# A change to a kernel

A Trainium2 kernel in Tile for eight cores. Each change is traced through the code before it is run; then its result is given, and at the end why.

## The inputs

From the reference program:

~~~python
D_MODEL = 2048
BATCH = 1
SEQ = 256
DEPTH = 1
D_MIX = D_MODEL
D_FOX = D_MIX // 2
D_HGRN = D_MIX - D_FOX
FOX_HEADS = 8
FOX_HEAD_DIM = D_FOX // FOX_HEADS
HGRN_EXPAND = 128
HGRN_HEADS = D_HGRN // HGRN_EXPAND
HGRN_DV = D_HGRN // HGRN_HEADS
D_FF = 5632
CONV_WIDTH = 3
PLE_DIM = 256
Q_BLOCK = 128
CHUNK = 64
EPS = 1e-6
OFF_FOX_K = D_FOX
OFF_FOX_V = 2 * D_FOX
OFF_FOX_F = 3 * D_FOX
OFF_HG_Q = OFF_FOX_F + FOX_HEADS
OFF_HG_F = OFF_HG_Q + D_HGRN
OFF_HG_I = OFF_HG_F + D_HGRN
OFF_HG_G = OFF_HG_I + D_HGRN
N_IN = OFF_HG_G + D_HGRN
kernel_name = 'fox_hgrn2_parallel_hybrid_block'
_drawn_inputs = setup_float32
def setup_float32(seed: int = 0) -> dict:
    key = jax.random.key(0)
    ks = jax.random.split(key, 20)
    f32 = jnp.float32
    def nrm(k, shape, fan_in):
        return jax.random.normal(k, shape, f32) * fan_in ** -0.5
    def gain(k, shape):
        return 1.0 + 0.01 * jax.random.normal(k, shape, f32)
    return {
        'x': jax.random.normal(ks[0], (BATCH, SEQ, D_MODEL), f32),
        'p': jax.random.normal(ks[1], (DEPTH, BATCH, SEQ, PLE_DIM), f32),
        'g_mix_pre': gain(ks[2], (DEPTH, D_MODEL)),
        'w_in': nrm(ks[3], (DEPTH, D_MODEL, N_IN), D_MODEL),
        'b_fox_f': jax.random.uniform(ks[4], (DEPTH, FOX_HEADS), f32, minval=1.0, maxval=4.0),
        'w_hgrn_lb': 0.1 * jax.random.normal(ks[5], (DEPTH, D_HGRN), f32),
        'g_hgrn_out': gain(ks[6], (DEPTH, HGRN_DV)),
        'w_out': nrm(ks[7], (DEPTH, D_MIX, D_MODEL), D_MIX),
        'g_mix_post': gain(ks[8], (DEPTH, D_MODEL)),
        'g_ffn_pre': gain(ks[9], (DEPTH, D_MODEL)),
        'w_up': nrm(ks[10], (DEPTH, D_MODEL, 2 * D_FF), D_MODEL),
        'conv_w': nrm(ks[11], (DEPTH, CONV_WIDTH, 2 * D_FF), CONV_WIDTH),
        'conv_b': 0.01 * jax.random.normal(ks[12], (DEPTH, 2 * D_FF), f32),
        'w_down': nrm(ks[13], (DEPTH, D_FF, D_MODEL), D_FF),
        'g_ffn_post': gain(ks[14], (DEPTH, D_MODEL)),
        'g_ple_in': gain(ks[15], (DEPTH, D_MODEL)),
        'w_ple_gate': nrm(ks[16], (DEPTH, D_MODEL, D_MODEL), D_MODEL),
        'w_ple_proj': nrm(ks[17], (DEPTH, PLE_DIM, D_MODEL), PLE_DIM),
        'g_ple_post': gain(ks[18], (DEPTH, D_MODEL)),
    }
def setup_float32(seed=0):
    import zlib
    import numpy as np
    out = dict(_drawn_inputs(seed))
    spreads = {}
    factors = {'g_mix_pre': 3.495,
     'g_hgrn_out': 34.377,
     'g_mix_post': 35.768,
     'g_ffn_pre': 40.4,
     'conv_b': 41.867,
     'g_ffn_post': 184.293,
     'g_ple_in': 175.018,
     'g_ple_post': 200.0}
    for name, (base, spread) in spreads.items():
        noise = np.random.default_rng([zlib.crc32(name.encode()), seed]).standard_normal(out[name].shape)
        drawn = base * np.exp(spread * noise) if base else spread * noise
        out[name] = __import__('jax').numpy.asarray(drawn.astype(out[name].dtype))
    for name, factor in factors.items():
        out[name] = (out[name] * factor).astype(out[name].dtype)
    return out
def setup_inputs():
    return {k: jnp.asarray(v).astype(jnp.bfloat16) for k, v in setup_float32(0).items()}
~~~

## The kernel

This version passes the check below.

~~~python
import numpy as np
import concourse.bass as bass
from concourse import mybir
from concourse.libnrt import PhysicalAddress, get_dma_mask_from_physical, logical_to_physical_core_id
ACTF = mybir.ActivationFunctionType
ALU = mybir.AluOpType
AX = mybir.AxisListType
BF = mybir.dt.bfloat16
HF = mybir.dt.float16
F32 = mybir.dt.float32
EPS = 1e-6
D = 2048
G8 = [list(range(8))]
HS = (64, 32, 16, 8, 4, 2, 1)
def input_shard_spec():
    a = ("core_a", "core_b", "hbm")
    c = ("hbm", "core_a", "core_b")
    return {
        "x": (None, None, "hbm"),
        "w_in": (None, "hbm", None),
        "g_mix_pre": (None, "hbm"),
        "w_out": (None, None, c),
        "w_down": (None, a, None),
        "w_ple_gate": (None, None, c),
        "w_ple_proj": (None, None, c),
        "g_mix_post": (None, c),
        "g_ffn_pre": (None, c),
        "g_ffn_post": (None, c),
        "g_ple_in": (None, c),
        "g_ple_post": (None, c),
    }
def _constants():
    t = np.arange(128)
    s = t[:, None]
    cols = [s > t]
    for h in HS:
        mid = t - t % (2 * h) + h - 1
        lower = (t % (2 * h)) < h
        cols.append(np.where(lower, (s > t) & (s <= mid), (s > mid) & (s <= t)))
    cols.append(s <= t)
    s32, t32 = np.arange(128)[:, None] % 32, np.arange(32)[None, :]
    for h in HS[2:]:
        same = (s32 // (2 * h)) == (t32 // (2 * h))
        cols.append(same & (s32 % (2 * h) < h) & (t32 % (2 * h) >= h))
    cols.append(s32 == t32)
    cols.append(np.where(s < t, -1e30, 0.0))
    return np.concatenate(cols, axis=1).astype(mybir.dt.np(BF))
def kernel(tc, ins, outs):
    nc = tc.nc
    pid = nc.sync.partition_id()
    E = mybir.EngineType
    with (
        tc.sbuf_pool(name="sb", bufs=1) as sb,
        tc.sbuf_pool(name="wk", bufs=2) as wk,
        tc.psum_pool(name="ps", bufs=1) as pp,
        tc.manual_schedule(engines={E.PE, E.Activation, E.DVE, E.Pool, E.SP}),
    ):
        _body(tc, nc, ins, outs, pid, sb, wk, pp)
def _body(tc, nc, ins, outs, pid, sb, wk, pp):
    act, vec, pool, pe, sp = nc.scalar, nc.vector, nc.gpsimd, nc.tensor, nc.sync
    share = {"fs00": "Yh0", "fs01": "Yf0", "fs10": "Yh1", "fs11": "Yf1", "fr00": "w_k", "fr01": "w_hg",
             "fr10": "w_v", "fr11": "x", "HP0": "w_hf", "HP1": "w_hq", "OT0": "EK", "OT1": "EQ", "HG": "EB",  "w_mx": "hT",
             "w_g": "w_o", "aT0": "prod", "uc0": "cst", "cb0": "snd0", "cb1": "snd1", "cb2": "snd2",
             "mg_m0": "r_hf", "mg_m1": "r_hq", "h_m0": "gg", "h_m1": "ge", "mg_f0": "r_k", "mg_f1": "r_hg",
             "h_f0": "r_v", "h_f1": "r_if", "t_z0": "gs", "t_z1": "ro", "u_z0": "r_q", "u_z1": "rB", "z0": "zt", "z1": "ab",
             "t_q": "t_hq", "t_k": "t_hq", "t_hg": "t_hq"}
    def S(name, shape, dt=BF):
        return sb.tile(shape, dt, name=name, tag=share.get(name, name))
    def W(name, shape, dt=BF):
        return wk.tile(shape, dt, name=name)
    def P(bank, name, shape, dt=F32):
        return pp.tile(shape, dt, name=name, tag=f"b{bank}")
    def mm(out, lhsT, rhs, start, stop):
        return pe.matmul(out, lhsT, rhs, start=start, stop=stop, skip_group_check=True)
    def after(inst, other):
        tc.add_manual_dep(inst.ins, other.ins.name,
                          mybir.DependencyInfo(mybir.DependencyClass.Sync, mybir.DependencyReason.DATA),
                          reason="placed by hand")
    slot_of = [(j % 4) * 2 + j // 4 for j in range(8)]
    epst = S("epst", [128, 1], F32)
    vec.memset(epst[:], EPS)
    def rsqrt(out, ssum, n):
        act.activation(out, ssum, ACTF.Ln, scale=1.0 / n, bias=epst[:])
        act.activation(out, out, ACTF.Exp, scale=-0.5)
    pair = pid // 2
    x = S("x", [128, 2, 1024])
    xsrc = ins["x"][0].rearrange("(a p) f -> p a f", p=128)
    for a in range(2):
        act.dma_start(out=x[:, a, :], in_=xsrc[:, a, :])
    act.preload_act_table_set("natural_log_exp_and_others")
    gv = S("gv", [13, 128])
    sp.dma_start(out=gv[0:8, :], in_=ins["g_mix_pre"][0].rearrange("(k f) -> k f", f=128))
    const = nc.inline_tensor(_constants(), name="mix_consts")
    cst = S("cst", list(const.shape))
    c_seg = cst[:, 0:1024]
    c_pre = cst[:, 1024:1152]
    c_msk = cst[:, 1152:1344]
    c_cau = cst[:, 1344:1472]
    win = ins["w_in"][0].rearrange("(kt p) n -> p kt n", p=128)
    def load_in(name, off, gate=None, n=256):
        t = S(name, [128, 8, n])
        d = sp.dma_start(out=t[:, :, 0:256], in_=win[:, :, bass.ds(pair * 256 + off, 256)])
        if gate is not None:
            after(d, gate)
        return t
    w_hf = load_in("w_hf", 4104)
    w_hq = load_in("w_hq", 3080)
    mine = {e: e.partition_id() % 2 for e in (act, vec)}
    other = {e: (e.partition_id() + 1) % 2 for e in (act, vec)}
    ident = S("ident", [128, 128])
    pool.memset(ident[:], 1.0)
    pool.affine_select(ident[:], ident[:], pattern=[[1, 128]], base=0, channel_multiplier=-1,
                       compare_op=ALU.is_equal, fill=0.0)
    identf = S("identf", [128, 128], F32)
    pool.tensor_copy(identf[:], ident[:])
    identh = S("identh", [128, 128], HF)
    pool.tensor_copy(identh[:], ident[:])
    onec = S("onec", [128, 256])
    pool.memset(onec[:], 1.0)
    c_one = onec[:, 0:128]
    onef = S("onef", [128, 128], F32)
    pool.memset(onef[:], 1.0)
    def warm(bank, n):
        pw = P(bank, "pwarm", [128, 256])
        for _ in range(n):
            mm(pw[:], c_one, onec[:], True, True)
    AT = S("AT", [128, 2, 128], HF)
    pool.memset(AT[:], 0.0)
    Yh = [S(f"Yh{b}", [128, 8, 128], HF) for b in range(2)]
    Yf = [S(f"Yf{b}", [128, 8, 128], HF) for b in range(2)]
    STm = [S(f"STm{b}", [128, 8, 3], F32) for b in range(2)]
    H = [S(f"H{b}", [128, 8, 256], HF) for b in range(2)]
    fs = [[S(f"fs{b}{p}", [128, 8, 128]) for p in range(2)] for b in range(2)]
    def gather(cc, sem, dst, src):
        inc = cc.remote_dma_broadcast_einops(dst, src, remote_sem=sem, repeat="R p f -> S p R f")
        cc.wait_inc(sem, inc, acquire=[dst])
    names = ("ss", "hf", "hq", "if", "q", "k", "hg", "v")
    width = {"ss": 2, "if": 258}
    recv = {n: S("r_" + n, [128, width.get(n, 256)], F32) for n in names}
    flat = [t[:] for t in Yh + Yf] + [STm[0][:], STm[1][:], H[0][:], H[1][:]] + [recv[n][:] for n in names]
    with tc.collective(replica_groups=G8, shared_outs=flat, sems=len(flat)) as cc:
        def sendbuf(n):
            w = width.get(n, 256)
            return sb.tile([128, w], F32, name="s_" + n, tag=f"snd{names.index(n) % 3}")
        def swap(n, src):
            sem = cc.sems[8 + names.index(n)]
            for arm in tc.SwitchCoreId([mybir.EngineType.Pool], n=128):
                dst = logical_to_physical_core_id(arm.logical ^ 1, arm.node_id_4, trn_type="TRN2")
                pa = PhysicalAddress.from_phys(dst)
                cc.remote_dma(recv[n][:], src[:], remote_sem=sem, pid=pa.pnc, routing_id=pa.rid,
                              dma_engine_mask=get_dma_mask_from_physical(arm.pa.phys, dst))
            cc.wait_inc(sem, 16, acquire=[recv[n][:]])
        ss = S("ss", [128, 2, 2], F32)
        s0 = S("s0", [128, 2], F32)
        rx = S("rx", [128, 2], F32)
        warm(5, 9)
        pg = P(6, "pg", [128, 8], BF)
        pe.transpose(pg[:], gv[0:8, :], ident[0:8, 0:8])
        gT = S("gT", [128, 8], F32)
        hT_ = S("hT", [128, 8, 256], HF)
        hT = [hT_[:, k, :] for k in range(8)]
        ptx = [P(g, f"ptx{g}", [128, 4, 128], BF) for g in range(4)]
        def evac(g):
            a, k0 = g // 2, 4 * (g % 2)
            o = hT_[:, k0 : k0 + 4, 128 * a : 128 * a + 128]
            if g != 1:
                vec.tensor_tensor(o, ptx[g][:], gT[:, k0 : k0 + 4].unsqueeze(2).to_broadcast([128, 4, 128]), ALU.mult)
            else:
                for k in range(4):
                    act.activation(o[:, k, :], ptx[g][:, k, :], ACTF.Copy, scale=gT[:, k0 + k : k0 + k + 1])
        for a in range(2):
            for kt in range(8):
                pe.transpose(ptx[2 * a + kt // 4][:, kt % 4, :], x[:, a, 128 * kt : 128 * kt + 128], ident[:])
        def square(a):
            ja = S(f"ja{a}", [128, 512])
            jv = S(f"jv{a}", [128, 512])
            act.activation(ja[:], x[:, a, 0:512], ACTF.Square, accum_out=ss[:, a, 0:1])
            return vec.scalar_tensor_tensor(jv[:], x[:, a, 512:1024], 1.0, x[:, a, 512:1024], ALU.mult, ALU.mult,
                                            accum_out=ss[:, a, 1:2])
        sq = square(0)
        vec.tensor_copy(gT[:], pg[:])
        evac(0)
        evac(1)
        evac(2)
        evac(3)
        square(1)
        sso = sendbuf("ss")
        vec.tensor_tensor(sso[:], ss[:, :, 0], ss[:, :, 1], ALU.add)
        swap("ss", sso)
        w_if = load_in("w_if", 5128, sq, 258)
        def tokmajor(bank, name, w, hook=None):
            ps = P(bank, name, [128, 2, 256])
            for b in range(2):
                if b and hook:
                    hook()
                for kt in range(8):
                    m = mm(ps[:, b, :], hT[kt][:, 128 * b : 128 * b + 128], w[:, kt, 0:256], b == 0 and kt == 0, kt == 7)
            return ps, m
        def featmajor(bank, name, w):
            ps = P(bank, name, [128, 2, 256])
            for h in range(2):
                for kt in range(8):
                    m = mm(ps[:, h, :], w[:, kt, 128 * h : 128 * h + 128], hT[kt], h == 0 and kt == 0, kt == 7)
            return ps, m
        def tok(ps, e, which, b=None):
            c = bass.ds(which[e] * 128, 128)
            return ps[:, :, c] if b is None else ps[:, b, c]
        def send_feat(n, ps):
            o = sendbuf(n)
            act.copy(o[:].unsqueeze(1), ps[:, bass.ds(other[act], 1), :])
            swap(n, o)
        def sum_feat(n, ps):
            t = S(f"t_{n}", [128, 256], F32)
            vec.tensor_tensor(t[:].unsqueeze(1), ps[:, bass.ds(mine[vec], 1), :], recv[n][:].unsqueeze(1), ALU.add)
            return t
        pz, m_hf = tokmajor(4, "pz_hf", w_hf)
        d = sp.dma_start(out=w_if[:, :, 256:258], in_=win[:, :, bass.ds(pair * 2 + 3072, 2)])
        after(d, m_hf)
        for i, n in enumerate(("g_ffn_pre", "g_ple_in")):
            d = sp.dma_start(out=gv[8 + 2 * i : 10 + 2 * i, :], in_=ins[n][0].rearrange("(k f) -> k f", f=128))
            after(d, m_hf)
        d = sp.dma_start(out=gv[12:13, :], in_=ins["g_hgrn_out"][0:1, :])
        after(d, m_hf)
        bfox = S("bfox", [128, 1])
        d = sp.dma_start(out=bfox[:], in_=ins["b_fox_f"][0:1, bass.ds(pid, 1)].to_broadcast([128, 1]))
        after(d, m_hf)
        d = sp.dma_start(out=cst[:], in_=const[:, :])
        after(d, m_hf)
        w_q = load_in("w_q", 0, m_hf)
        s_hf = sendbuf("hf")
        act.copy(s_hf[:].rearrange("p (b c) -> p b c", b=2), tok(pz, act, other))
        swap("hf", s_hf)
        vec.tensor_tensor(s0[:], sso[:], recv["ss"][:], ALU.add)
        rsqrt(rx[:], s0[:], D)
        diag = S("diag", [128, 2, 128], F32)
        for a in range(2):
            vec.tensor_scalar(diag[:, a, :], ident[:], rx[:, a : a + 1], None, ALU.mult)
        ps_hq, m_hq = featmajor(7, "ps_hq", w_hq)
        send_feat("hq", ps_hq)
        prB = P(6, "prB", [128, 2, 128])
        for a in range(2):
            m_rb = mm(prB[:, a, :], onef[:], diag[:, a, :], True, True)
        w_k = load_in("w_k", 1024, m_rb)
        rB = S("rB", [128, 256], F32)
        zt = S("zt", [128, 2, 128], F32)
        ab = S("ab", [128, 2, 128], F32)
        zm = S("zm", [128, 2, 128], F32)
        lf = S("lf", [128, 2, 128], HF)
        kk = S("kk", [128, 2, 128], HF)
        vec.tensor_tensor(zt[:], tok(pz, vec, mine), recv["hf"][:].rearrange("p (b c) -> p b c", b=2), ALU.add)
        for b in range(2):
            vec.tensor_scalar(zt[:, b], zt[:, b], rx[:, b : b + 1], None, ALU.mult)
        act.activation(ab[:], zt[:], ACTF.Abs)
        act.activation(ab[:], ab[:], ACTF.Exp, scale=-1.0)
        act.activation(ab[:], ab[:], ACTF.Ln, bias=1.0)
        vec.tensor_scalar(zm[:], zt[:], 0.0, -1.0, ALU.max, ALU.mult)
        vec.tensor_copy(rB[:], prB[:].rearrange("p a t -> p (a t)"))
        pz_if, _ = tokmajor(5, "pz_if", w_if)
        pf = P(0, "pf", [128, 2, 2])
        for b in range(2):
            for kt in range(8):
                m_if = mm(pf[:, b, :], hT[kt][:, 128 * b : 128 * b + 128], w_if[:, kt, 256:258], b == 0 and kt == 0, kt == 7)
        w_hg = load_in("w_hg", 6152, m_if)
        s_if = sendbuf("if")
        vec.scalar_tensor_tensor(lf[:], zt[:], 0.0, ab[:], ALU.min, ALU.subtract)
        vec.tensor_tensor(zm[:], zm[:], ab[:], ALU.subtract)
        zf = S("zf", [128, 2, 1], F32)
        vec.tensor_copy(s_if[:, 256:258].unsqueeze(2), pf[:, :, bass.ds(other[vec], 1)])
        vec.tensor_copy(zf[:], pf[:, :, bass.ds(mine[vec], 1)])
        act.activation(kk[:], zm[:], ACTF.Exp)
        qT = S("qT", [128, 2, 128], HF)
        t_hq = sum_feat("hq", ps_hq)
        vec.tensor_tensor(qT[:].rearrange("p b t -> p (b t)"), t_hq[:], rB[:], ALU.mult)
        s_i = s_if[:, 0:256].rearrange("p (b c) -> p b c", b=2)
        for b in range(2):
            act.activation(s_i[:, b], tok(pz_if, act, other, b), ACTF.Copy, scale=rx[:, b : b + 1])
        swap("if", s_if)
        EB = S("EB", [128, 2, 8, 128], HF)
        for b in range(2):
            for c in range(2):
                pD = P(2 * b + c, f"pD{b}{c}", [128, 512])
                if b == 1 and c == 0:
                    mm(pD[:, 0:128], lf[:, b, :], c_pre, True, True)
                    mm(pD[:, 128:512], lf[:, b, :], c_seg[:, 128:512], True, True)
                else:
                    mm(pD[:], lf[:, b, :], c_seg[:, 512 * c : 512 * c + 512], True, True)
                act.activation(EB[:, b, 4 * c : 4 * c + 4, :].rearrange("p l t -> p (l t)"), pD[:], ACTF.Exp)
        pkT = P(4, "pkT", [128, 2, 128], HF)
        for b in range(2):
            pe.transpose(pkT[:, b, :], kk[:, b, :], identh[:])
        kT = S("kT", [128, 2, 128], HF)
        vec.tensor_copy(kT[:], pkT[:])
        ps_q, m_q = featmajor(6, "ps_q", w_q)
        w_v = load_in("w_v", 2048, m_q)
        send_feat("q", ps_q)
        ps_k, m_k = featmajor(7, "ps_k", w_k)
        w_o = S("w_o", [128, 16, 256])
        osrc = ins["w_out"][0].rearrange("(kt p) n -> p kt n", p=128)
        def load_o(gate, q):
            d = sp.dma_start(out=w_o[:, 8 * q : 8 * q + 8, :], in_=osrc[:, 8 * q : 8 * q + 8, :])
            after(d, gate)
        load_o(m_k, 0)
        send_feat("k", ps_k)
        EK = S("EK", [128, 2, 8, 128], HF)
        EQ = S("EQ", [128, 2, 8, 128], HF)
        def products(e, b, c, which=(0, 1)):
            for dst, src, skip in [((EK, kT, 1), (EQ, qT, 0))[i] for i in which]:
                l0 = 1 if c == 0 and b == skip else 4 * c
                l1 = 4 * c + 4
                e.tensor_tensor(dst[:, b, l0:l1, :], EB[:, b, l0:l1, :],
                                src[:, b, :].unsqueeze(1).to_broadcast([128, l1 - l0, 128]), ALU.mult)
        ps_hg, m_hg = featmajor(4, "ps_hg", w_hg)
        products(vec, 0, 0)
        products(vec, 0, 1)
        fa = S("fa", [128, 2], F32)
        lff = S("lff", [128, 2], HF)
        zf_ = zf[:, :, 0]
        bfx = S("bfx", [128, 1], F32)
        vec.tensor_copy(bfx[:], bfox[:])
        vec.tensor_tensor(zf_, zf_, recv["if"][:, 256:258], ALU.add)
        for b in range(2):
            vec.tensor_scalar(zf[:, b, :], zf[:, b, :], rx[:, b : b + 1], bfx[:], ALU.mult, ALU.add)
        act.activation(fa[:], zf_, ACTF.Abs)
        act.activation(fa[:], fa[:], ACTF.Exp, scale=-1.0)
        act.activation(fa[:], fa[:], ACTF.Ln, bias=1.0)
        products(vec, 1, 0)
        products(vec, 1, 1)
        send_feat("hg", ps_hg)
        load_o(m_hg, 1)
        t_q = sum_feat("q", ps_q)
        fq = S("fq", [128, 256], HF)
        vec.scalar_tensor_tensor(fq[:], t_q[:], float(128 ** -0.5), rB[:], ALU.mult, ALU.mult)
        vec.tensor_scalar(zf_, zf_, 0.0, -1.0, ALU.min, ALU.mult)
        vec.tensor_tensor(lff[:], zf_, fa[:], ALU.add)
        fk = S("fk", [128, 256], HF)
        t_k = sum_feat("k", ps_k)
        vec.tensor_tensor(fk[:], t_k[:], rB[:], ALU.mult)
        iv = S("iv", [128, 2, 128], HF)
        r_i = recv["if"][:, 0:256].rearrange("p (b c) -> p b c", b=2)
        for b in range(2):
            vec.scalar_tensor_tensor(iv[:, b], tok(pz_if, vec, mine, b), rx[:, b : b + 1], r_i[:, b], ALU.mult, ALU.add)
        pAd = P(1, "pAd", [128, 2, 6, 32])
        for b in range(2):
            for g in range(4):
                sl = slice(32 * g, 32 * g + 32)
                mm(pAd[sl, b, 5, :], kT[:, b, sl], qT[:, b, sl], True, True)
                for l in range(5):
                    mm(pAd[sl, b, l, :], EK[:, b, 3 + l, sl], EQ[:, b, 3 + l, sl], True, True)
        pA = P(0, "pA", [128, 3, 128])
        for b in range(2):
            mm(pA[0:64, 1 + b, 64:128], EK[:, b, 1, 0:64], EQ[:, b, 1, 64:128], True, True)
            mm(pA[0:32, 1 + b, 32:64], EK[:, b, 2, 0:32], EQ[:, b, 2, 32:64], True, True)
            mm(pA[64:96, 1 + b, 96:128], EK[:, b, 2, 64:96], EQ[:, b, 2, 96:128], True, True)
        m_sc = mm(pA[:, 0, :], EK[:, 0, 0, :], EQ[:, 1, 0, :], True, True)
        prod = S("prod", [128, 2, 192], F32)
        red = S("red", [128, 2, 32], F32)
        vec.tensor_tensor(prod[:], pAd[:].rearrange("p b l t -> p b (l t)"),
                          c_msk.unsqueeze(1).to_broadcast([128, 2, 192]), ALU.mult)
        vec.tensor_reduce(red[:], prod[:].rearrange("p b (l t) -> p b t l", l=6), AX.X, ALU.add)
        A01 = S("A01", [128, 128], HF)
        act.copy(AT[0:64, :, 64:128], pA[0:64, 1:3, 64:128])
        act.copy(AT[0:32, :, 32:64], pA[0:32, 1:3, 32:64])
        act.copy(AT[64:96, :, 96:128], pA[64:96, 1:3, 96:128])
        act.copy(A01[:], pA[:, 0, :])
        for g in range(4):
            sl = slice(32 * g, 32 * g + 32)
            (act.copy if g == 1 else vec.tensor_copy)(AT[sl, :, 32 * g : 32 * g + 32], red[sl, :, :])
        pS = P(3, "pS", [128, 384])
        bc = lambda b: lff[:, b : b + 1].to_broadcast([128, 128])
        mm(pS[:, 0:128], bc(0), c_pre, True, False)
        mm(pS[:, 128:256], bc(0), c_pre, False, False)
        mm(pS[:, 256:384], bc(0), c_one, False, False)
        mm(pS[:, 256:384], bc(1), c_pre, False, False)
        mm(pS[:, 0:128], ident[:], c_cau, False, False)
        m_s = mm(pS[:, 256:384], ident[:], c_cau, False, False)
        mm(pS[:, 0:128], fq[:, 0:128], fk[:, 0:128], False, True)
        mm(pS[:, 128:384], fq[:, 128:256], fk[:], False, True)
        t_hg = sum_feat("hg", ps_hg)
        gg = S("gg", [128, 256], F32)
        ge = S("ge", [128, 256], F32)
        vec.tensor_tensor(gg[:], t_hg[:], rB[:], ALU.mult)
        nmx = S("nmx", [128, 2], F32)
        sm = S("sm", [128, 2], F32)
        Pr = S("Pr", [128, 384], HF)
        rng = (slice(0, 128), slice(128, 384))
        for b in range(2):
            vec.tensor_reduce(nmx[:, b : b + 1], pS[:, rng[b]], AX.X, ALU.max, negate=True)
        act.activation(ge[:], gg[:], ACTF.Abs)
        act.activation(ge[:], ge[:], ACTF.Exp, scale=-1.0)
        act.activation(ge[:], ge[:], ACTF.Ln, bias=1.0)
        for b in range(2):
            act.activation(Pr[:, rng[b]], pS[:, rng[b]], ACTF.Exp, bias=nmx[:, b : b + 1], accum_out=sm[:, b : b + 1])
        pO = P(0, "pO", [128, 2, 128])
        pg2 = P(6, "pg2", [128, 13], BF)
        def hook():
            mm(pO[:, 0, :], iv[:, 0, :], AT[:, 0, :], True, True)
            mm(pO[:, 1, :], iv[:, 0, :], A01[:], False, False)
            mm(pO[:, 1, :], iv[:, 1, :], AT[:, 1, :], False, True)
            pe.transpose(pg2[:], gv[:], ident[0:13, 0:13])
        pz_v, m_v = tokmajor(2, "pz_v", w_v, hook)
        s_v = sendbuf("v")
        r_v = recv["v"][:].rearrange("p (b c) -> p b c", b=2)
        c_v = act.copy(s_v[:].rearrange("p (b c) -> p b c", b=2), tok(pz_v, act, other))
        swap("v", s_v)
        gT2 = S("gT2", [128, 5], F32)
        vec.tensor_copy(gT2[:], pg2[:, 8:13])
        osq = S("osq", [128, 256])
        pO_ = pO[:].rearrange("p b t -> p (b t)")
        act.activation(osq[:], pO_, ACTF.Square)
        pR = P(1, "pR", [128, 256])
        mm(pR[:], c_one, osq[:], True, True)
        ro = S("ro", [128, 256], F32)
        act.activation(ro[:], pR[:], ACTF.Ln, scale=1.0 / 128, bias=epst[:])
        vec.scalar_tensor_tensor(ge[:], gg[:], 0.0, ge[:], ALU.min, ALU.subtract)
        vec.reciprocal(sm[:], sm[:])
        for b in range(2):
            vec.tensor_scalar(Pr[:, rng[b]], Pr[:, rng[b]], sm[:, b : b + 1], None, ALU.mult)
        pPT = P(5, "pPT", [128, 3, 128], HF)
        for j in range(3):
            pe.transpose(pPT[:, j, :], Pr[:, 128 * j : 128 * j + 128], identh[:])
        PT = S("PT", [128, 3, 128], HF)
        gs = S("gs", [128, 256], F32)
        vec.scalar_tensor_tensor(gs[:], gg[:], gT2[:, 4:5], pO_, ALU.mult, ALU.mult)
        vec.scalar_tensor_tensor(ro[:], ro[:], -0.5, ge[:], ALU.mult, ALU.add)
        vec.tensor_copy(PT[:], pPT[:])
        act.activation(ro[:], ro[:], ACTF.Exp)
        vs = S("vs", [128, 2, 128], F32)
        vv = S("vv", [128, 2, 128], HF)
        vec.tensor_tensor(vs[:], tok(pz_v, vec, mine), r_v, ALU.add)
        for b in range(2):
            vec.tensor_scalar(vv[:, b], vs[:, b], rx[:, b : b + 1], None, ALU.mult)
        warm(3, 12)
        pY = P(6, "pY", [128, 2, 128])
        mm(pY[:, 0, :], vv[:, 0, :], PT[:, 0, :], True, True)
        mm(pY[:, 1, :], vv[:, 0, :], PT[:, 1, :], False, False)
        mm(pY[:, 1, :], vv[:, 1, :], PT[:, 2, :], False, True)
        yhg = S("yhg", [128, 256], HF)
        yfx = S("yfx", [128, 256], HF)
        y_hg = vec.tensor_tensor(yhg[:], gs[:], ro[:], ALU.mult)
        y_done = vec.tensor_copy(yfx[:], pY[:].rearrange("p b t -> p (b t)"))
        for b in range(2):
            gather(cc, cc.sems[b], Yh[b][:], yhg[:, 128 * b : 128 * b + 128])
            gather(cc, cc.sems[2 + b], Yf[b][:], yfx[:, 128 * b : 128 * b + 128])
        warm(3, 14)
        def load(gate, out, in_):
            d = sp.dma_start(out=out, in_=in_)
            after(d, gate)
        w_u = S("w_u", [128, 16, 2, 704])
        usrc = ins["w_up"][0].rearrange("(kt p) n -> p kt n", p=128)
        def load_u(gate, q0, q1):
            for q in range(q0, q1):
                k = 2 * (q // 2)
                load(gate, w_u[:, k : k + 2, q % 2, :], usrc[:, k : k + 2, bass.ds(pid * 704 + 5632 * (q % 2), 704)])
        xo = S("xo", [128, 2, 256])
        load_u(m_hg, 0, 1)
        load_u(m_sc, 1, 2)
        load_u(m_s, 2, 3)
        load_u(c_v, 3, 5)
        load(y_hg, xo[:], xsrc[:, :, bass.ds(pair * 256, 256)])
        gp = {n: S(n, [128, 256]) for n in ("g_mix_post", "g_ffn_post", "g_ple_post")}
        load(y_hg, gp["g_mix_post"][:], ins["g_mix_post"][0:1, :].to_broadcast([128, 256]))
        cwr = S("cwr", [8, 704])
        for half in range(2):
            cols = bass.ds(pid * 704 + 5632 * half, 704)
            load(y_done, cwr[3 * half : 3 * half + 3, :], ins["conv_w"][0][:, cols])
            load(y_done, cwr[6 + half : 7 + half, :], ins["conv_b"][0:1, cols])
        pt = S("pt", [128, 2, 256])
        load(y_done, pt[:], ins["p"][0, 0].rearrange("(a p) f -> p a f", p=128))
        w_pr = S("w_pr", [128, 2, 256])
        load(y_done, w_pr[:], ins["w_ple_proj"][0].rearrange("(k p) n -> p k n", p=128))
        load_u(y_done, 5, 6)
        def stats(b, name, src, gpost, res):
            st = S(f"st_{name}{b}", [128, 3], F32)
            mg = S(f"mg_{name}{b}", [128, 256], F32)
            j1, j2, j3 = (W(f"j{i}", [128, 256]) for i in range(3))
            vec.tensor_tensor(mg[:], src, gpost, ALU.mult)
            act.activation(j1[:], src, ACTF.Square, accum_out=st[:, 0:1])
            vec.scalar_tensor_tensor(j2[:], mg[:], 2.0, res, ALU.mult, ALU.mult, accum_out=st[:, 1:2])
            m = act.activation(j3[:], mg[:], ACTF.Square, accum_out=st[:, 2:3])
            return st, mg, m
        def post_rstd(b, name, ST):
            rd = S(f"rd_{name}{b}", [128, 3], F32)
            r = S(f"r_{name}{b}", [128, 2], F32)
            vec.tensor_reduce(rd[:], ST[:].rearrange("p r f -> p f r"), AX.X, ALU.add)
            rsqrt(r[:, 0:1], rd[:, 0:1], D)
            return rd, r
        def pre_rstd(b, name, rd, r, ssq):
            q = S(f"q_{name}{b}", [128, 1], F32)
            vec.scalar_tensor_tensor(q[:], rd[:, 2:3], r[:, 0:1], rd[:, 1:2], ALU.mult, ALU.add)
            vec.scalar_tensor_tensor(q[:], q[:], r[:, 0:1], ssq, ALU.mult, ALU.add)
            rsqrt(r[:, 1:2], q[:], D)
            return q
        def residual(b, name, mg, r, res, dt=F32):
            h = S(f"h_{name}{b}", [128, 256], dt)
            vec.scalar_tensor_tensor(h[:], mg[:], r[:, 0:1], res, ALU.mult, ALU.add)
            return h
        def featurize(b, name, t, gpre, bank, dt, idn):
            pT = P(bank, f"pT_{name}{b}", [128, 2, 128], dt)
            o = S(f"o_{name}{b}", [128, 2, 128], dt)
            for m in range(2):
                pe.transpose(pT[:, m, :], t[:, 128 * m : 128 * m + 128], idn[:])
            d = vec.tensor_tensor(o[:], pT[:], gpre.unsqueeze(2).to_broadcast([128, 2, 128]), ALU.mult)
            return o, d, pT
        def project(b):
            pM = P(5 + b, f"pM{b}", [128, 256])
            gates = []
            for half, Y in ((1, Yh[b]), (0, Yf[b])):
                for k in range(8):
                    i = mm(pM[:], Y[:, k, :], w_o[:, 8 * half + k, :],
                           half == 1 and k == 0, half == 0 and k == 7)
                gates.append(i)
            st, mg, m = stats(b, "m", pM[:], gp["g_mix_post"][:], xo[:, b, :])
            gather(cc, cc.sems[4 + b], STm[b][:], st[:])
            return mg, m, gates
        def mix_norm(b, mg, rd, r, bank):
            q = pre_rstd(b, "m", rd, r, s0[:, b : b + 1])
            h = residual(b, "m", mg, r, xo[:, b, :])
            hn = S(f"hn{b}", [128, 256], HF)
            vec.tensor_scalar(hn[:], h[:], r[:, 1:2], None, ALU.mult)
            o, d, pT = featurize(b, "m", hn, gT2[:, 0:2], bank, HF, identh)
            gather(cc, cc.sems[6 + b], H[b][:], o[:].rearrange("p m t -> p (m t)"))
            if b == 1:
                vec.tensor_tensor(og[:], pT[:], gT2[:, 2:4].unsqueeze(2).to_broadcast([128, 2, 128]), ALU.mult)
                act.activation(sq1[:], q[:], ACTF.Ln, scale=1.0 / D, bias=epst[:])
                act.activation(sq1[:], sq1[:], ACTF.Exp, scale=0.5)
            return h, q, d
        w_mx = S("w_mx", [128, 16, 128])
        ubank = ((0, 1, 2), (3, 4, 7))
        NS = (4, 4, 3)
        pU = [None, None]
        def up_banks(b):
            pU[b] = [P(ubank[b][i], f"pU{b}{i}", [128, 4, 128]) for i in range(3)]
        def up_mm(b, slot, kt):
            w = w_mx[:, kt, :] if slot == 10 else w_u[:, kt, slot % 2, 128 * (slot // 2) : 128 * (slot // 2) + 128]
            mm(pU[b][slot // 4][:, slot % 4, :], w, H[b][:, slot_of[kt // 2], 128 * (kt % 2) : 128 * (kt % 2) + 128],
               kt == 0 and slot % 4 == 0, kt == 15)
        def up(b, KO, k0=0):
            for kt in range(k0, KO):
                for slot in range(10):
                    up_mm(b, slot, kt)
            for i in range(3):
                for kt in range(KO, 16):
                    for slot in range(4 * i, min(4 * i + 4, 10)):
                        up_mm(b, slot, kt)
            for kt in range(16):
                up_mm(b, 10, kt)
        sq1 = S("sq1", [128, 1], F32)
        og = S("og", [128, 2, 128], HF)
        mg0, m0, g0 = project(0)
        load_u(m0, 6, 9)
        rd0, r0 = post_rstd(0, "m", STm[0])
        mg1, m1, g1 = project(1)
        pcw = P(3, "pcw", [128, 6, 8], BF)
        for j in range(5):
            pe.transpose(pcw[:, j, :], cwr[:, 128 * j : 128 * j + 128], ident[0:8, 0:8])
        pe.transpose(pcw[0:64, 5, :], cwr[:, 640:704], ident[0:8, 0:8])
        pe.transpose(pcw[64:128, 5, :], cwr[:, 640:704], ident[0:8, 0:8])
        ppT = P(4, "ppT", [128, 2, 256], BF)
        for k in range(2):
            for a in range(2):
                pe.transpose(ppT[:, k, 128 * a : 128 * a + 128], pt[:, a, 128 * k : 128 * k + 128], ident[:])
        h1, q1 = [None] * 2, [None] * 2
        warm(1, 10)
        h1[0], q1[0], d0 = mix_norm(0, mg0, rd0, r0, 5)
        load_u(d0, 9, 16)
        pT = S("pT", [128, 2, 256])
        vec.tensor_copy(pT[:], ppT[:])
        rd1, r1 = post_rstd(1, "m", STm[1])
        pE = P(7, "pE", [128, 2, 256])
        for b in range(2):
            for k in range(2):
                mm(pE[:, b, :], pT[:, k, 128 * b : 128 * b + 128], w_pr[:, k, :], b == 0 and k == 0, b == 1 and k == 1)
        cw = S("cw", [128, 11, 4], F32)
        cwp = cw[:, 0:10, :].rearrange("p (j two) f -> p two j f", two=2)
        for half in range(2):
            vec.tensor_copy(cwp[:, half, :, 0:3], pcw[:, 0:5, 3 * half : 3 * half + 3])
            vec.tensor_copy(cwp[:, half, :, 3:4], pcw[:, 0:5, 6 + half : 7 + half])
            sl = slice(64 * half, 64 * half + 64)
            vec.tensor_copy(cw[sl, 10, 0:3], pcw[sl, 5, 3 * half : 3 * half + 3])
            vec.tensor_copy(cw[sl, 10, 3:4], pcw[sl, 5, 6 + half : 7 + half])
        warm(1, 8)
        cwh = S("cwh", [128, 11, 1], HF)
        vec.tensor_copy(cwh[:], cw[:, :, 1:2])
        up_banks(0)
        for kt in range(2):
            for slot in range(10):
                up_mm(0, slot, kt)
        h1[1], q1[1], d1 = mix_norm(1, mg1, rd1, r1, 6)
        eh = S("eh", [128, 2, 256], F32)
        act.copy(eh[:], pE[:])
        w_d = S("w_d", [128, 6, D])
        dsrc = ins["w_down"][0]
        for j in range(6):
            n = 64 if j == 5 else 128
            load(d1, w_d[0:n, j, :], dsrc[128 * j : 128 * j + n, :])
        w_g = S("w_g", [128, 16, 256])
        gsrc = ins["w_ple_gate"][0].rearrange("(kt p) n -> p kt n", p=128)
        for q in range(2):
            load(d1, w_g[:, 8 * q : 8 * q + 8, :], gsrc[:, 8 * q : 8 * q + 8, :])
        for n in ("g_ffn_post", "g_ple_post"):
            load(d1, gp[n][:], ins[n][0:1, :].to_broadcast([128, 256]))
        for q in range(8):
            for half in range(2):
                pool.tensor_copy(w_mx[:, 2 * q : 2 * q + 2, 64 * half : 64 * half + 64],
                                 w_u[:, 2 * q : 2 * q + 2, half, 640:704])
    fr = [[S(f"fr{b}{p}", [128, 8, 128]) for p in range(2)] for b in range(2)]
    STf = [S(f"STf{b}", [128, 8, 3], F32) for b in range(2)]
    HP = [S(f"HP{b}", [128, 8, 256]) for b in range(2)]
    STz = [S(f"STz{b}", [128, 8, 1], F32) for b in range(2)]
    OT = [S(f"OT{b}", [128, 8, 256]) for b in range(2)]
    HG = S("HG", [128, 8, 256], HF)
    flat = [t[:] for u in (fr[0], fr[1], STf, HP, STz, OT, [HG]) for t in u]
    with tc.collective(replica_groups=G8, shared_outs=flat, sems=13) as cc:
        hal = S("hal", [128, 11, 2], F32)
        hc = S("hc", [128, 11, 2], F32)
        hm = S("hm", [128, 11], F32)
        aT = [S(f"aT{b}", [128, 6, 128]) for b in range(2)]
        cbs = {}
        def conv_head(b, i, then=None):
            n = NS[i]
            lo = 4 * i
            uc = S(f"uc{(3 * b + i) % 2}", [128, 4, 128], HF)
            cb = S(f"cb{i}", [128, 4, 128], HF)
            c1 = S("c1", [128, 4, 128], HF)
            c0 = S("c0", [128, 4, 128], HF)
            cbs[b, i] = cb
            act.copy(uc[:, 0:n, :], pU[b][i][:, 0:n, :])
            if then:
                then()
            if b == 0:
                pool.tensor_copy(hal[:, lo : lo + n, :], uc[:, 0:n, 126:128])
            for s in range(n):
                w = cw[:, lo + s, :]
                if s % 2 or b == 0:
                    act.activation(cb[:, s, :], uc[:, s, :], ACTF.Identity, scale=w[:, 2:3], bias=w[:, 3:4])
                else:
                    vec.tensor_scalar(cb[:, s, :], uc[:, s, :], w[:, 2:3], w[:, 3:4], ALU.mult, ALU.add)
                if s % 2:
                    act.activation(c0[:, s, :], uc[:, s, :], ACTF.Copy, scale=w[:, 0:1])
                else:
                    vec.tensor_scalar(c0[:, s, :], uc[:, s, :], w[:, 0:1], None, ALU.mult)
            vec.tensor_tensor(c1[:, 0:n, :], uc[:, 0:n, :], cwh[:, lo : lo + n, :].to_broadcast([128, n, 128]), ALU.mult)
            vec.tensor_tensor(cb[:, 0:n, 1:128], cb[:, 0:n, 1:128], c1[:, 0:n, 0:127], ALU.add)
            vec.tensor_tensor(cb[:, 0:n, 2:128], cb[:, 0:n, 2:128], c0[:, 0:n, 0:126], ALU.add)
            if b == 1:
                vec.tensor_tensor(cb[:, 0:n, 0:2], cb[:, 0:n, 0:2], hc[:, lo : lo + n, :], ALU.add)
        def conv_tail(b, i):
            cb = cbs[b, i]
            sg = W("sg", [128, 2, 128], HF)
            act.activation(sg[:], cb[:, 0 : 3 : 2, :], ACTF.Silu)
            if i == 2:
                um = W("um", [64, 128], HF)
                vec.tensor_copy(um[:], cb[64:128, 2, :])
                vec.tensor_tensor(aT[b][:, 4, :], sg[:, 0, :], cb[:, 1, :], ALU.mult)
                vec.tensor_tensor(aT[b][0:64, 5, :], sg[0:64, 1, :], um[:], ALU.mult)
            else:
                vec.tensor_tensor(aT[b][:, 2 * i : 2 * i + 2, :], sg[:], cb[:, 1:4:2, :], ALU.mult)
        up(0, 12, 2)
        up_banks(1)
        act.preload_act_table_set("silu_and_others")
        conv_head(0, 0)
        conv_head(0, 1)
        conv_tail(0, 0)
        conv_head(0, 2)
        conv_tail(0, 1)
        conv_tail(0, 2)
        pool.tensor_tensor(hc[:, :, 0], hal[:, :, 1], cw[:, :, 1], ALU.mult)
        pool.tensor_tensor(hm[:], hal[:, :, 0], cw[:, :, 0], ALU.mult)
        pool.tensor_tensor(hc[:, :, 0], hc[:, :, 0], hm[:], ALU.add)
        pool.tensor_tensor(hc[:, :, 1], hal[:, :, 1], cw[:, :, 0], ALU.mult)
        up(1, 0)
        dbank = ((0, 1, 2, 5), (3, 4, 7, 6))
        def down(b, c):
            pd = P(dbank[b][c], f"pd{b}{c}", [128, 8, 64])
            for j in range(6):
                np_ = 64 if j == 5 else 128
                mm(pd[:].rearrange("p r f -> p (r f)"), aT[b][0:np_, j, :],
                   w_d[0:np_, j, :].rearrange("p (r q f) -> p q r f", r=8, q=4)[:, c], j == 0, j == 5)
            return pd
        def evacuate(b, c, pd, e):
            c2 = 64 * (c % 2)
            (act.copy if e is act else vec.tensor_copy)(
                fs[b][c // 2][:, :, c2 : c2 + 64].rearrange("p (k h) f -> p h k f", h=2),
                pd[:].rearrange("p (h k) f -> p h k f", h=2))
            if c % 2:
                p = c // 2
                sem = cc.sems[2 * b + p]
                inc = cc.remote_dma_broadcast_einops(fr[b][p][:], fs[b][p][:], remote_sem=sem,
                                                     rearrange="R P S F -> S P R F")
                cc.wait_inc(sem, inc, acquire=[fr[b][p][:]])
        def reduced(b, pF=None, pieces=(0, 1)):
            pF = pF or P(dbank[b][0], f"pF{b}", [128, 256])
            for p in pieces:
                for r in range(8):
                    mm(pF[:, 128 * p : 128 * p + 128], ident[:], fr[b][p][:, r, :], p == 0 and r == 0, r == 7)
            return pF
        def ff_stats(b, pF):
            st, mg, _ = stats(b, "f", pF[:], gp["g_ffn_post"][:], h1[b][:])
            gather(cc, cc.sems[4 + b], STf[b][:], st[:])
            return mg
        def ple_rows(b, mg):
            rd, r = post_rstd(b, "f", STf[b])
            hb = residual(b, "fb", mg, r, h1[b][:], BF)
            pre_rstd(b, "f", rd, r, q1[b][:])
            return hb, r
        def ple_turn(b, hb):
            pT = P(dbank[b][1], f"pT_f{b}", [128, 2, 128], BF)
            for m in range(2):
                pe.transpose(pT[:, m, :], hb[:, 128 * m : 128 * m + 128], ident[:])
            return pT
        def ple_send(b, pT, mg, r):
            o = S(f"o_f{b}", [128, 2, 128], BF)
            vec.tensor_tensor(o[:], pT[:], gT2[:, 2:4].unsqueeze(2).to_broadcast([128, 2, 128]), ALU.mult)
            gather(cc, cc.sems[6 + b], HP[b][:], o[:].rearrange("p m t -> p (m t)"))
            return residual(b, "f", mg, r, h1[b][:])
        def ple_mm(pG, X, k0=0, k1=16):
            for kt in range(k0, k1):
                mm(pG[:], X[:, slot_of[kt // 2], 128 * (kt % 2) : 128 * (kt % 2) + 128], w_g[:, kt, :], kt == 0, kt == 15)
        def gated(b, t):
            z = S(f"z{b}", [128, 256], F32)
            jz = W("j0", [128, 256])
            st = S(f"st_z{b}", [128, 1], F32)
            vec.tensor_tensor(z[:], t[:], eh[:, b, :], ALU.mult)
            vec.scalar_tensor_tensor(jz[:], z[:], 1.0, z[:], ALU.mult, ALU.mult, accum_out=st[:])
            gather(cc, cc.sems[8 + b], STz[b][:], st[:])
            return z
        def gain(z):
            vec.tensor_tensor(z[:], z[:], gp["g_ple_post"][:], ALU.mult)
        def finish(b, z, h2):
            rd = S(f"rd_z{b}", [128, 1], F32)
            r = S(f"r_z{b}", [128, 1], F32)
            ot = S(f"ot{b}", [128, 256])
            vec.tensor_reduce(rd[:], STz[b][:].rearrange("p r f -> p f r"), AX.X, ALU.add)
            rsqrt(r[:], rd[:], D)
            vec.scalar_tensor_tensor(ot[:], z[:], r[:], h2[:], ALU.mult, ALU.add)
            gather(cc, cc.sems[10 + b], OT[b][:], ot[:])
            for h in range(2):
                sp.dma_start(out=outs[0][0][128 * b : 128 * b + 128, 1024 * h : 1024 * h + 1024].rearrange("t (k f) -> t k f", k=4),
                             in_=OT[b][:, h : 8 : 2, :])
        gather(cc, cc.sems[12], HG[:], og[:].rearrange("p m t -> p (m t)"))
        conv_head(1, 0)
        conv_head(1, 1)
        conv_tail(1, 0)
        pdA = [down(0, c) for c in range(4)]
        conv_head(1, 2, lambda: evacuate(0, 0, pdA[0], act))
        conv_tail(1, 1)
        evacuate(0, 1, pdA[1], act)
        conv_tail(1, 2)
        evacuate(0, 2, pdA[2], vec)
        evacuate(0, 3, pdA[3], act)
        act.preload_act_table_set("natural_log_exp_and_others")
        pdB = [down(1, 0)]
        pF0 = reduced(0)
        pdB += [down(1, 1)]
        evacuate(1, 0, pdB[0], act)
        mgA = ff_stats(0, pF0)
        evacuate(1, 1, pdB[1], vec)
        pdB += [down(1, 2)]
        rdA, rA = post_rstd(0, "f", STf[0])
        hbA = residual(0, "fb", mgA, rA, h1[0][:], BF)
        pTA = ple_turn(0, hbA)
        pdB += [down(1, 3)]
        evacuate(1, 2, pdB[2], vec)
        pre_rstd(0, "f", rdA, rA, q1[0][:])
        h2A = ple_send(0, pTA, mgA, rA)
        evacuate(1, 3, pdB[3], act)
        pF1 = P(dbank[1][0], "pF1", [128, 256])
        reduced(1, pF1, (0,))
        pGA = P(7, "pG0", [128, 256])
        ple_mm(pGA, HP[0], 0, 5)
        reduced(1, pF1, (1,))
        ple_mm(pGA, HP[0], 5, 10)
        mgB = ff_stats(1, pF1)
        pTB = P(4, "pT_f1", [128, 2, 128])
        for m in range(2):
            pe.transpose(pTB[:, m, :], mgB[:, 128 * m : 128 * m + 128], identf[:])
        ple_mm(pGA, HP[0], 10, 16)
        oB = S("o_f1", [128, 2, 128])
        vec.tensor_tensor(oB[:], pTB[:], gT2[:, 2:4].unsqueeze(2).to_broadcast([128, 2, 128]), ALU.mult)
        gather(cc, cc.sems[7], HP[1][:], oB[:].rearrange("p m t -> p (m t)"))
        tA = S("t_z0", [128, 256], F32)
        uA = S("u_z0", [128, 256], F32)
        act.activation(tA[:], pGA[:], ACTF.Abs, scale=rA[:, 1:2])
        vec.tensor_scalar(uA[:], pGA[:], rA[:, 1:2], 0.0, ALU.mult, ALU.min)
        act.activation(tA[:], tA[:], ACTF.Exp, scale=-1.0)
        act.activation(tA[:], tA[:], ACTF.Ln, bias=1.0)
        vec.tensor_tensor(tA[:], uA[:], tA[:], ALU.subtract)
        act.activation(tA[:], tA[:], ACTF.Exp)
        pGh = P(5, "pGh", [128, 256])
        ple_mm(pGh, HG)
        rdB, rB_ = post_rstd(1, "f", STf[1])
        zA = gated(0, tA)
        pre_rstd(1, "f", rdB, rB_, q1[1][:])
        gain(zA)
        Gh = S("Gh", [128, 256], F32)
        act.activation(Gh[:], pGh[:], ACTF.Copy, scale=sq1[:])
        finish(0, zA, h2A)
        act.preload_act_table_set("sigmoid_and_others")
        h2B = residual(1, "f", mgB, rB_, h1[1][:])
        pGB = P(6, "pG1", [128, 256])
        ple_mm(pGB, HP[1])
        tB = S("t_z1", [128, 256], F32)
        vec.scalar_tensor_tensor(tB[:], pGB[:], rB_[:, 0:1], Gh[:], ALU.mult, ALU.add)
        act.activation(tB[:], tB[:], ACTF.Sigmoid, scale=rB_[:, 1:2])
        act.preload_act_table_set("natural_log_exp_and_others")
        zB = gated(1, tB)
        gain(zB)
        finish(1, zB, h2B)
~~~

## The check

Each version is built for the chip and then run in the instruction-level simulator with its race detector on. The run must end, and the outputs must be finite and agree with the reference within bounds. A version can fail by a data race, a semaphore race, a deadlock, NaN or inf, wrong values, a read of memory that it has not written, or a refusal by the build. The simulator fills memory that was never written with NaN and refuses most reads of bytes that still belong to an earlier tile. Tile gives a tile its slot at its first write; tiles of one tag take their slots in the order in which the code first writes them, while other ready work may be reordered; a deadlock over slots is found when the kernel is built. The race detector takes semaphore waits and drains, with what follows from them, as order. Queue order serves between TensorE's matmuls and transposes, except in the row-tile case below; on another engine it does not order a compute instruction's write after an earlier compute instruction's read, whatever the distance. It also counts as data races, when nothing orders them, two engines on one PSUM bank and 32-partition quadrant, reads included; two matmuls from different row tiles of one tiling mode into one bank and quadrant; and two Pool instructions in which different Q7 cores both read or both write the same 16 partitions, the cores being counted from each operand's start partition. A wait on an engine's compute instruction covers its earlier compute instructions. Most reads of SBUF or PSUM bytes last written under another tensor's name are refused, padding included.

## Change 1, to the kernel above

~~~diff
--- before.py
+++ after.py
@@ -608,6 +608,8 @@
     HP = [S(f"HP{b}", [128, 8, 256]) for b in range(2)]
     STz = [S(f"STz{b}", [128, 8, 1], F32) for b in range(2)]
     OT = [S(f"OT{b}", [128, 8, 256]) for b in range(2)]
+    for b in range(2):
+        pool.memset(OT[b][:], 0.0)
     HG = S("HG", [128, 8, 256], HF)
     flat = [t[:] for u in (fr[0], fr[1], STf, HP, STz, OT, [HG]) for t in u]
     with tc.collective(replica_groups=G8, shared_outs=flat, sems=13) as cc:
@@ -726,6 +728,16 @@
             return z
         def gain(z):
             vec.tensor_tensor(z[:], z[:], gp["g_ple_post"][:], ALU.mult)
+        def to_first(sem, dst, src):
+            for arm in tc.SwitchCoreId([mybir.EngineType.Pool], n=128):
+                rank = arm.logical % 8
+                first = logical_to_physical_core_id(arm.logical - rank, arm.node_id_4, trn_type="TRN2")
+                pa = PhysicalAddress.from_phys(first)
+                peers = [logical_to_physical_core_id(arm.logical - rank + r, arm.node_id_4, trn_type="TRN2") for r in range(8)]
+                cc.remote_dma(dst[:, rank, :], src[:], remote_sem=sem, pid=pa.pnc, routing_id=pa.rid,
+                              dma_engine_mask=get_dma_mask_from_physical(arm.pa.phys, first))
+                if rank == 0:
+                    cc.wait_inc(sem, sum(bin(get_dma_mask_from_physical(p, first)).count("1") for p in peers), acquire=[dst[:]])
         def finish(b, z, h2):
             rd = S(f"rd_z{b}", [128, 1], F32)
             r = S(f"r_z{b}", [128, 1], F32)
@@ -733,7 +745,7 @@
             vec.tensor_reduce(rd[:], STz[b][:].rearrange("p r f -> p f r"), AX.X, ALU.add)
             rsqrt(r[:], rd[:], D)
             vec.scalar_tensor_tensor(ot[:], z[:], r[:], h2[:], ALU.mult, ALU.add)
-            gather(cc, cc.sems[10 + b], OT[b][:], ot[:])
+            to_first(cc.sems[10 + b], OT[b], ot)
             for h in range(2):
                 sp.dma_start(out=outs[0][0][128 * b : 128 * b + 128, 1024 * h : 1024 * h + 1024].rearrange("t (k f) -> t k f", k=4),
                              in_=OT[b][:, h : 8 : 2, :])
~~~

### Trace

1. Hunks in the diff's order.
- Hunk 1 adds `pool.memset(OT[b][:], 0.0)` for b = 0, 1. It touches `OT0` (tag "EK") and `OT1` (tag "EQ"), each [128, 8, 256] bf16, on Pool, before the second collective opens.
- Hunk 2 adds `to_first(sem, dst, src)`: a Pool switch over 128 arms, one `cc.remote_dma` per arm into `dst[:, rank, :]`, and a `cc.wait_inc` only in arms with rank 0.
- Hunk 3 makes `finish` call `to_first(cc.sems[10 + b], OT[b], ot)` in place of the broadcast `gather`. It touches semaphores 10 and 11, `OT[b]` and `ot`. The two output DMAs below it are unchanged.

2. The memset's operand. It writes SBUF, which Pool may write; the Trainium skill's GPSIMD page lists memset among that engine's operations and bars only PSUM. The operand is 2048 bf16 elements, 4096 bytes per partition. `EK` is [128, 2, 8, 128] fp16, also 4096 bytes, so the tag does not grow. The same holds for `EQ` and `OT1`. No space question arises.

3. Is the memset a slot hazard? The last readers of `EK` and `EQ` are the score matmuls into `pAd` and `pA`, ending at `m_sc`. `OT0` and `OT1` are declared and first written after these in code order. Tile's release of `EK` depends on all its accessors, so the Pool memset waits for those PE reads. They are finished well before the last Pool work of the first collective, the `w_mx` copies. There is no cycle: nothing needed by the matmuls depends on the memset. The two memsets both start at partition 0, so different Q7 cores do not meet on the same 16 partitions.

4. Can a remote write into `OT` on core 0 overtake core 0's memset? The memset stands before `with tc.collective(... shared_outs=flat ...)`, and `flat` contains `OT`. How the entry handshake waits on earlier local writers is not printed. By data, core 7 sends its `ot` only after `STz[b]` holds all eight parts, since `rd_z` reduces it, so core 0 must already have sent its own statistics. Core 0 sends these from Pool inside the collective, in program order after the memset. Pool program order alone is not completion, but the earlier gathers and waits lie between. This gives at least a long path; no failure is established here.

5. Shapes and slots. For logical 0, rank = 0 and the destination is `OT[b][:, 0, :]`, [128, 256]. For logical 3, rank = 3 and it is slot 3. For logical 7 it is slot 7. The source `ot` is [128, 256] bf16, so shapes and dtypes match. For logical 8 to 127 the arms exist but the eight-core run does not take them. The eight slots are disjoint, and `acquire=[dst[:]]` covers all of them.

6. Is the slot order the one the output DMAs expect? A core owns column block j with `slot_of[j] = (j % 4) * 2 + j // 4`. For j = 0 this is 0, for j = 3 it is 6, for j = 4 it is 1, for j = 7 it is 7. The store for h = 0 reads slots 0, 2, 4, 6, which are blocks 0 to 3, columns 0 to 1023. For h = 1 it reads 1, 3, 5, 7, blocks 4 to 7. Rank as the slot index therefore gives core 0 the full rows in the right order, as the old `R p f -> S p R f` did.

7. Does the wait count on core 0 match the increments? The wait is the sum of the set bits of eight engine masks toward the first core. In `swap` a neighbour's transfer with such a mask is waited for with `16`. If the neighbour's mask has 16 bits, popcount and the constant agree. For a farther peer the mask may have fewer bits, and whether a remote DMA then posts one increment per masked engine or always 16 is not printed. The Trainium skill's DMA page says each participating engine posts +1, and that for HWDGE the issuing sequencer fills up to 16; it does not state the remote masked case. A shortfall would let the wait pass early, an excess would hang it. The formula computes its total per mask deliberately; neither failure can be shown from the printed lines. Rank 0's transfer to itself is likewise undecided.

8. Semaphores 10 and 11 elsewhere. Each call has its own semaphore and each is used once in the second collective, so b = 0 increments cannot meet the b = 1 wait. On ranks 1 to 7 there is no wait and no transfer aimed at them, so these semaphores receive nothing there. There is no missing increment to hang on.

9. What do ranks 1 to 7 store? Take rank 3. Its arm runs `cc.remote_dma(dst[:, rank, :], ...)` toward `first`, which is core 0's memory. No line now writes rank 3's own `OT[b]` except the memset. The `sp.dma_start(out=outs[0][0][...], in_=OT[b][:, h : 8 : 2, :])` is not conditional on rank. So rank 3 reads defined zeros and stores zeros over rows 0 to 127 and 128 to 255, in both column halves. The memset closes the unwritten-read question, but only by making the stored value 0.

10. Are those zeros in a checked output? Before the change every core received all eight slots and stored the full result into `outs[0]`; `input_shard_spec` describes inputs only, and no printed line restricts the result to rank 0. If the cores shared one output buffer, the zeros of seven cores would contend with core 0's rows. If each core has its own, seven of the eight copies are zero, where the reference is x plus three normalized branches with large gains. Which copies the comparison reads is not printed. If only core 0's copy is read, steps 5 and 6 give a correct result.

11. Other places. `ot` is fully written by `scalar_tensor_tensor` before the transfer, and has its own tag per b, so nothing overwrites it. `STz` still uses the old gather. No PSUM access changes, and no activation table order changes.

12. Weighing. The certain finding is that ranks 1 to 7 deposit zeros as their result on every schedule, finite but far from the reference. It is harmless only if the comparison reads core 0 alone. The mask-derived count is a possible but unproven fault, and the memset order looks closed. The forecast is wrong values, with a substantial remaining chance of a pass because the choice of compared core is unseen.

Verdict before the run: it gives wrong values (chance of passing: 40 in 100).

### Result

The version passed the check.

## Why change 1 passed

A near version deadlocked:

~~~text
concourse.bass_interp.DeadlockException: Deadlock detected!
 Core 0 deadlocked waiting for Sem111 (collective_10_88), sem=112 is_ge 144 in instruction I-8973
 Core 0 deadlocked waiting for Sem97 (barrier_Pool_Activation_PE_DVE_SP_release), sem=0 is_ge 1 in instruction I-6002
~~~

From that version to this one:

~~~diff
--- before.py
+++ after.py
@@ -734,8 +734,9 @@
                 first = logical_to_physical_core_id(arm.logical - rank, arm.node_id_4, trn_type="TRN2")
                 pa = PhysicalAddress.from_phys(first)
+                peers = [logical_to_physical_core_id(arm.logical - rank + r, arm.node_id_4, trn_type="TRN2") for r in range(8)]
                 cc.remote_dma(dst[:, rank, :], src[:], remote_sem=sem, pid=pa.pnc, routing_id=pa.rid,
                               dma_engine_mask=get_dma_mask_from_physical(arm.pa.phys, first))
                 if rank == 0:
-                    cc.wait_inc(sem, 128, acquire=[dst[:]])
+                    cc.wait_inc(sem, sum(bin(get_dma_mask_from_physical(p, first)).count("1") for p in peers), acquire=[dst[:]])
         def finish(b, z, h2):
             rd = S(f"rd_z{b}", [128, 1], F32)
~~~

The easiest place to break is the count on core 0. `to_first` sends eight parts to rank 0, each over the engines of its own mask, and only `if rank == 0:` announces a total. The total must equal what those masks post.

The line that keeps it right is `sum(bin(get_dma_mask_from_physical(p, first)).count("1") for p in peers)`. The near version announced `128`, 16 for each of eight senders, and stopped at `sem=112 is_ge 144`, short by 32. The target 144 is 128 above 16; that 16 is likely left by the first collective's `swap("hq", ...)` on `cc.sems[8 + names.index(n)]`, index 10. If so, 96 arrived. The sum of the masks is not printed, but the passing run fits it. The deciding rule, that a remote DMA posts one count per engine in its mask, comes from the code, the message and the passing run; the DMA page says so only of participating engines.

Ranks 1 to 7 announce nothing in their arm. The join pads them to the largest total, so their stores are not left waiting. They store the zeros of `pool.memset(OT[b][:], 0.0)`, which keeps those reads defined. Core 0 stores all eight slots. The version passed, so the check evidently does not hold those zeros against the reference; where it does this is not printed.

On a chip. No chip run of this version is shown, and a pass in the simulator leaves that open.

The trace in hindsight. Step 12 went wrong in its forecast. That ranks 1 to 7 store zeros is true, but it weighed them as wrong values, although step 10 had just said that the compared copies are not printed. Steps 9 and 10 traced the stores correctly; the assumption that every core's copy is compared was never established, and `to_first` is built so that only rank 0 gathers the result. Steps 5 and 6 already showed core 0's rows in the right order.

Step 7 left the count open. The mask argument `dma_engine_mask=get_dma_mask_from_physical(arm.pa.phys, first)` and the sum use the same function for the same eight senders, so the announced count follows the engines used.

Step 8's "no wait" on those ranks misses the join, which pads them up to rank 0's total. Step 4 leaned on waits lying between, but `cc.wait_inc` executes nothing and holds no engine by default. Its order was therefore not proved by those waits; the run reported no race there.

To carry over. When an eight-way broadcast becomes sends to one core with engine masks, total the mask bits of all senders for the receiver's count instead of assuming 16 each. Before calling the other cores' outputs wrong, establish which copies the check compares.
